# A change to a kernel

A Trainium2 kernel in raw Bass. Each change is traced through the code before it is run; then its result is given, and at the end why.

## The inputs

From the reference program:

~~~python
D_MODEL = 1024
BATCH = 1
SEQ = 256
DEPTH = 1
CHUNK = 64
D_MIX = D_MODEL
N_GROUPS = 4
GROUP_W = D_MIX // N_GROUPS
HEAD_DIM = 64
FOX_HEADS = GROUP_W // HEAD_DIM
FOX_DH = HEAD_DIM
Q_BLOCK = 128
FOX_BIAS_INIT = 2.0
GDN_HEADS = GROUP_W // HEAD_DIM
GDN_DK = HEAD_DIM
GDN_DV = HEAD_DIM
GDN_CONV = 4
HG_HEADS = GROUP_W // HEAD_DIM
HG_DK = HEAD_DIM
HG_DV = HEAD_DIM
HG_KW = HG_HEADS * HG_DK
GLA_HEADS = GROUP_W // HEAD_DIM
GLA_DV = HEAD_DIM
GLA_DK = HEAD_DIM // 2
GLA_KW = GLA_HEADS * GLA_DK
GLA_RANK = 16
GLA_NORM = 16.0
LA_BLOCK = 16
D_FF = ((8 * D_MODEL // 3 + 255) // 256) * 256
FFN_CONV = 3
EPS = 1e-6
IN_SIZES = (
    3 * GROUP_W, FOX_HEADS,
    3 * GROUP_W, GDN_HEADS, GDN_HEADS, GROUP_W,
    HG_KW, HG_KW, GROUP_W, GROUP_W,
    2 * GLA_KW, GROUP_W, GLA_RANK, GROUP_W,
)
IN_COLS = sum(IN_SIZES)
DEPTH_2 = 2
N_A_LAYERS = DEPTH_2 // 2
N_B_LAYERS = DEPTH_2 - N_A_LAYERS
CONV_WIDTH = 3
N_HEADS = 8
HEAD_DIM_2 = D_MODEL // (2 * N_HEADS)
def setup_inputs(seed=0):
    out = dict(first_inputs(seed))
    for name, value in second_inputs(seed + 1).items():
        if name != "x":
            out[name + "_2"] = value
    return out
def setup_inputs(seed=0):
    import zlib
    import numpy as np
    out = dict(_drawn_inputs(seed))
    spreads = {}
    factors = {'fox_b_f': 67.952, 'gla_b_gk': 3.324, 'ffn_conv_b': 2.87, 'g_pre_ple_2': 4.64}
    for name, (base, spread) in spreads.items():
        noise = np.random.default_rng([zlib.crc32(name.encode()), seed]).standard_normal(out[name].shape)
        drawn = base * np.exp(spread * noise) if base else spread * noise
        out[name] = jnp.asarray(drawn.astype(out[name].dtype))
    for name, factor in factors.items():
        out[name] = (out[name] * factor).astype(out[name].dtype)
    return out
~~~

## The kernel

This version passes the check below. Parts that the changes do not touch are left out, as marked.

~~~python
import math
from contextlib import ExitStack
import numpy as np
import concourse.bass as bass
from concourse import mybir
F = mybir.dt.float32
R = mybir.dt.float32r
I32 = mybir.dt.int32
ALU = mybir.AluOpType
ACT = mybir.ActivationFunctionType
AX = mybir.AxisListType.X
P = 128
TOK = 256
TT = TOK // P
D = 1024
KC = D // P
BLK = 2048
RING = 3
EPS = 1e-6
# ... lines 20 to 47 left out
MASK = {n: i for i, n in enumerate(MASKS)}
# ... lines 49 to 60 left out
    N_ROW += _n
PREP = ("norm1", "norm2", "pre_mix0", "pre_ffn0", "pre_ple0", "kv", "pre_ffn1", "pre_ple1")
ATT_ORDER = (("k", 0), ("k", 1), ("q", 0), ("q", 1), ("k", 2), ("q", 2), ("v", 0), ("k", 3), ("q", 3),
# ... lines 64 to 69 stand in the diff
def low_base(f):
    return WIDE * f + SC_WIDE * (f > 0)
ONCE = {
# ... lines 73 to 93 left out
def build(nc, weights, small_in, x_in, masks_in, ident_in, channel_in, row_in, w_gk_in, p_in, table_in,
# ... lines 95 to 98 left out
    with ExitStack() as ctx:
        sems = {}
        def sem(name):
            if name not in sems:
                sems[name] = ctx.enter_context(nc.semaphore(name))
            return sems[name]
# ... lines 105 to 110 left out
        xn = sb("xn", [P, TT, D])
# ... lines 112 to 209 left out
        PS = ctx.enter_context(nc.psum_tensor("PS", [P, 8, 512], F))
        sq4 = xn.rearrange("p t n -> p (t n)").rearrange("p (b n) -> p b n", b=4)
# ... lines 212 to 214 left out
        def operand_of(p):
            return {"kv": (act_hi, act_lo), "pre_ple1": (last_hi, last_lo)}.get(PREP[p], (h_hi, h_lo))
# ... lines 217 to 227 left out
        low = place([P, 2, TOK])
# ... lines 229 to 237 left out
        r_x = place([P, TOK + 4])
# ... lines 239 to 254 left out
        att_stat = [place([P, 16]) for _ in range(2)]
# ... lines 256 to 295 left out
        def rows_of_chunk(c):
            return slice(c * CHUNK, (c + 1) * CHUNK)
# ... lines 298 to 300 left out
        QUARTERS = [slice(HALF * q, HALF * (q + 1)) for q in range(4)]
# ... lines 302 to 315 left out
        bank_summed, x_chunk = sem("bank_summed"), sem("x_chunk")
# ... lines 317 to 321 left out
        def bank_sum(u, i):
            return sum(SUMS_OF_ROW[:u]) + i
        def y_square(q, i):
            return sum(SQUARES_OF_POST[:q]) + i
        def y_sum(q, i=1):
# ... lines 327 to 333 stand in the diff
            return KC * (p + (p > 5)) + c + 1
        block = ctx.enter_context(nc.Block())
        @block.sync
        def _(sp):
            sp.dma_start(channel[:, 0:KC], channel_in[:, 0:KC]).then_inc(sem("gains_loaded"), 16)
            for b in range(4):
                sp.dma_start(x[:, 2 * b:2 * b + 2, :], x_in[:, 2 * b:2 * b + 2, :]).then_inc(sem(f"x_loaded{b}"), 16)
                quarter = slice(b * BLK // 4, (b + 1) * BLK // 4)
# ... lines 342 to 345 left out
            for half, done in enumerate((sem("half_loaded"), raw_loaded[2])):
                part = slice(half * BLK // 2, (half + 1) * BLK // 2)
                sp.dma_start(raw[:, 2, part], weights[1][:, part]).then_inc(done, 16)
# ... lines 349 to 353 left out
            def weights_in_pieces(n):
                sp.wait_ge(lo_ready, n - RING + 1)
                for piece in range(3):
                    rows = slice(32 * piece, 32 * piece + 32)
# ... lines 358 to 380 left out
            for b in range(4):
                t, half = divmod(b, 2)
                sp.wait_ge(x_chunk, 7 * KC + b + 1)
                sp.dma_start(out[t * P:(t + 1) * P, half * 512:(half + 1) * 512], by_quarter[:, b, :]).then_inc(sem("stored"), 16)
            sp.wait_ge(sem("stored"), 16 * 4)
        @block.gpsimd
        def _(pool):
            own, count = sem("pool_own"), [0]
            def link(ins):
                count[0] += 1
                ins.then_inc(own, 1)
                pool.wait_ge(own, count[0])
            pool.memset(eps[:, :], EPS).then_inc(once("eps_set")[0], 1)
# ... lines 394 to 396 left out
            link(pool.memset(table, NEG))
# ... lines 398 to 406 left out
            toeplitz = bass.AP(tensor=bias_by_key.tensor, offset=P - 1, ap=[[PER_KEY - 1, P], [N_DIST, N_HEADS], [1, TOK]])
            pool.dma_start(bias_t, toeplitz).then_inc(sem("bias_loaded"), 16)
            pool.wait_ge(sem("p_split"), 1)
# ... lines 410 to 415 stand in the diff
                return pe.matmul(o, lhs, rhs, start=start, stop=stop)
            def block_ready(n):
                pe.wait_ge(hi_ready, n + 1)
                pe.wait_ge(lo_ready, n + 1)
            def columns(n0, slot, bank, operand, channel_major=True, middle=(), chunks=None):
                block_ready(n0)
                a_hi, a_lo = operand
                for f in range(2):
# ... lines 424 to 426 left out
                    for k in range(KC):
# ... lines 428 to 436 left out
                        else:
                            tok = slice(f * P, (f + 1) * P)
                            at = slice(k * 256, (k + 1) * 256)
# ... lines 440 to 456 left out
            def columns_by_chunk(p, n0, banks, operand):
                a_hi, a_lo = operand
                high, low = [(k, 0) for k in range(KC)], [(k, 1) for k in range(KC)]
# ... lines 460 to 486 left out
            def columns_by_part(n0, bank, low_last, middle, chunks=None):
                slot = n0 % RING
                def part(w, lo, first=False, last=False):
# ... lines 490 to 502 left out
                if low_last:
# ... lines 504 to 506 left out
                    part(w_hi, True, last=True).then_inc(block_used, 1)
                else:
# ... lines 509 to 511 left out
                    part(w_lo, False, last=True).then_inc(block_used, 1)
            def channel_rows(n0, slot, operand, k0, first, final, bank_of=lambda c: c // 2, signal=True, at_chunk=None,
# ... lines 514 to 516 left out
                for c in order:
# ... lines 518 to 526 left out
                    if final and signal and c in signals:
                        last.then_inc(bank_summed, 1)
                last.then_inc(block_used, 1)
            def last_rows(n, operand, q, k0=6):
                def seven(c):
                    if c == 7:
                        pe.wait_ge(sem("y_squares"), y_square(q, 1))
                channel_rows(n, n % RING, operand, k0, False, True, at_chunk=seven, order=SIX_FIRST, signals=(6, 1, 3, 5))
# ... lines 535 to 550 left out
            def mean_of_y(q):
                o = PS[:, 7, 0:TOK]
                pe.wait_ge(sem("y_sum"), y_sum(q))
# ... lines 554 to 557 left out
                pe.wait_ge(sem("y_squares"), y_square(q, 5))
                add(o, ones[:, :], sq4[:, 3, TOK:512])
                pe.wait_ge(sem("y_sum"), y_sum(q, 2))
# ... lines 561 to 565 left out
            def mean_of_products(q):
                pe.wait_ge(sem("x_rstd"), 5)
                o = PS[:, 7, 0:TOK]
                chunk = lambda c: sq4[:, c // 2, (c % 2) * TOK:(c % 2 + 1) * TOK]
                for c in range(KC):
                    if c < 6:
                        pe.wait_ge(sem("y_squares"), y_square(q, c // 2 + 1))
                    else:
                        pe.wait_ge(sem("last_y_squares"), c - 5)
# ... lines 575 to 586 stand in the diff
                            last = add(o, lo, w_hi[:, slot, at])
                        if low:
                            last = add(o, hi, w_lo[:, slot, at], False, final and kk == 1)
                    return last
                n = STEP["ple_proj1"]
                block_ready(n)
                for b in range(4):
                    if b == 1:
                        mean_of_y(q)
                    if b == 3:
                        pe.wait_ge(sem("y_rstd"), q + 1)
                    last = token_major(n % RING, (p_hi, p_lo), 0, b, 4 + b, True, True)
                last.then_inc(block_used, 1)
                n = STEP["ple_gate1"]
                gate = lambda j, b: token_major((n + j) % RING, operand_of(p + 1), 2 * j, b, b, j == 0, j == 3)
                for j in range(2):
# ... lines 603 to 605 left out
                    for b in range(4):
                        if j == 0:
                            pe.wait_ge(sem("y_scaled"), T_PARTS * q + 2 + b)
                        last = gate(j, b)
# ... lines 610 to 616 left out
                def turn_x(b):
                    t, half = divmod(b, 2)
                    for c in range(4):
                        last = pe.transpose(PS[:, 4 + b, c * P:(c + 1) * P], x[:, 4 * half + c, t * P:(t + 1) * P], ident[:, :])
# ... lines 621 to 625 left out
                for b in range(2):
                    token_major((n + 2) % RING, operand_of(p + 1), 4, b, b, False, False, low=False)
                pe.wait_ge(lo_ready, n + 3)
                for b in range(2):
                    token_major((n + 2) % RING, operand_of(p + 1), 4, b, b, False, False, high=False)
                block_ready(n + 3)
                gate(3, 0).then_inc(bank_summed, 1)
                gate(3, 1).then_inc(bank_summed, 1)
                mean_by_token()
                gate(2, 2)
                pe.wait_ge(sem("x_rstd"), p + 2)
                pe.wait_ge(sem("proj_copied"), 5)
# ... lines 638 to 645 stand in the diff
                        at = (j % 2) * TOK + t * P
                        last = pe.transpose(PS[:, 4 + j // 2, at:at + P], xn[:, t, j * P:(j + 1) * P], ident[:, :])
                        if t == TT - 1 and j % 2:
                            last.then_inc(sem("mixed_turned"), 1)
            def gates():
# ... lines 651 to 653 left out
                mm(o[:, 0:8], mask("blk_tri"), th(gd))
                mm(o[:, 8:16], mask("blk_after"), th(gd))
                for c in range(2):
# ... lines 657 to 662 stand in the diff
                    at = slice(k * SMALL, (k + 1) * SMALL)
                    o = PS[0:SMALL, 7, 0:TOK]
                    add(o, w_hi[:, 0, at], h_hi[:, k, :], k == 0)
                    add(o, w_lo[:, 0, at], h_hi[:, k, :])
                    last = add(o, w_hi[:, 0, at], h_lo[:, k, :], False, k == KC - 1)
                    if k == KC - 1:
                        last.then_inc(block_used, 1)
                for k in range(KC):
                    if k % 2 == 0 and k < 6:
                        pe.wait_ge(sem("quarter_lo"), k // 2 + 1)
                    for lo in range(2):
# ... lines 674 to 677 left out
                        for f in range(2):
                            at = slice(k * 256 + f * P, k * 256 + (f + 1) * P)
                            o = PS[:, 5, f * TOK:(f + 1) * TOK]
# ... lines 681 to 691 stand in the diff
                pe.wait_ge(sem("proj_bank_read0"), 1)
                for t in range(TT):
                    last = pe.transpose(PS[:, 1, t * SMALL:(t + 1) * SMALL], small_t[:, t * P:(t + 1) * P],
# ... lines 695 to 702 left out
            def project(n, f, ks=range(KC)):
# ... lines 704 to 712 left out
                tok = slice(f * P, (f + 1) * P)
                if low_last:
                    last = project_by_part(n, f, slot, bank)
                for k in () if low_last else ks:
# ... lines 717 to 723 left out
                    else:
                        at = slice(k * 256, (k + 1) * 256)
# ... lines 726 to 731 left out
            def project_by_part(n, f, slot, bank):
                channel_major = MIX_ORDER[n] in CHANNEL_MAJOR
                o = PS[:, bank, f * TOK:(f + 1) * TOK]
                def product(w, h, k, first, final):
                    if channel_major:
                        at = k * 256 + f * P
                        return add(o, w[:, slot, at:at + P], h[:, k, :], first, final)
                    return add(o, h[:, k, f * P:(f + 1) * P], w[:, slot, k * 256:(k + 1) * 256], first, final)
# ... lines 740 to 749 left out
            def gdn_tokens(parts, ready):
                pe.wait_ge(sem("gk_read"), 1)
                pe.wait_ge(sem("gdn_convolved"), ready)
                for s in parts:
                    for t in range(TT):
                        for f in range(2):
                            last = pe.transpose(PS[:, s, t * TOK + f * P:t * TOK + (f + 1) * P],
                                                chm[:, 2 * s + f, t * P:(t + 1) * P], ident[:, :])
                last.then_inc(sem("gdn_token_major"), 1)
# ... lines 759 to 833 left out
            def gdn_state_in(c):
                t, half = divmod(c, 2)
# ... lines 836 to 847 left out
            def gdn_state_out(c):
                t, half = divmod(c, 2)
# ... lines 850 to 911 left out
            def la_exponents(k, part):
# ... lines 913 to 919 left out
                for t in range(TT):
                    first, second = MASK["e1"] + 2 * k, MASK["tri"] if k == 3 and t == 1 else MASK["e1"] + 2 * k + 1
# ... lines 922 to 927 left out
                last.then_inc(sem("hg_exps" if part == 0 else "gla_exps"), 1)
# ... lines 929 to 997 left out
            project(3, 0)
            project(3, 1)
# ... lines 1000 to 1007 stand in the diff
            project(6, 1)
            gdn_channels()
# ... lines 1010 to 1115 left out
            def ffn_and_ple(layer, p, q):
# ... lines 1117 to 1121 left out
                def mean_and_last_chunks(c):
                    if c == 2:
                        mean_of_y(q)
                    if c == 6:
                        pe.wait_ge(sem("y_rstd"), q + 1)
# ... lines 1127 to 1225 left out
        def _(act):
            own, count = sem("act_own"), [0]
            def mark(ins):
                count[0] += 1
                ins.then_inc(own, 1)
            def link(ins):
                mark(ins)
                act.wait_ge(own, count[0])
# ... lines 1234 to 1241 left out
            def prepare(p, splits_between=()):
                hi = operand_of(p)[0]
                for b in range(4):
# ... lines 1245 to 1248 left out
                    act.activation(sq4[:, b, :], flat(x[:, 2 * b:2 * b + 2, :]), ACT.Square).then_inc(sem("x_squares"), 1)
                    for n in splits_between[b:b + 1]:
                        ahead(n)
            def prepare_led(p, query=lambda c: None):
                hi, row = operand_of(p)[0], KC * (p - 1)
                def high(c, updates):
                    act.wait_ge(x_chunk, row + updates)
                    act.activation(hi[:, c, :], x[:, c, :], ACT.Identity, scale=ch(PREP[p], c)).then_inc(hi_chunk, 1)
                def square(b, updates):
                    act.wait_ge(x_chunk, row + updates)
                    act.activation(sq4[:, b, :], flat(x[:, 2 * b:2 * b + 2, :]), ACT.Square).then_inc(sem("x_squares"), 1)
# ... lines 1260 to 1277 left out
            def first_chunks():
                for b in range(4):
# ... lines 1280 to 1290 left out
                    act.activation(sq4[:, b, :], flat(x[:, 2 * b:2 * b + 2, :]), ACT.Square).then_inc(sem("x_squares"), 1)
# ... lines 1292 to 1310 left out
            def squares_of_y(u, q, n_used):
                act.wait_ge(bank_summed, bank_sum(u, 1))
                act.activation(sq4[:, 3, 0:TOK], PS[:, 3, 0:TOK], ACT.Square).then_inc(sem("y_squares"), 1)
                for b in range(3):
                    act.wait_ge(bank_summed, bank_sum(u, b + 2))
                    act.activation(sq4[:, b, :], PS[:, b, :], ACT.Square).then_inc(sem("y_squares"), 1)
                act.wait_ge(block_used, n_used)
                act.activation(sq4[:, 3, TOK:512], PS[:, 3, TOK:512], ACT.Square).then_inc(sem("y_squares"), 1)
# ... lines 1319 to 1323 left out
            def rstd_y(q):
                act.wait_ge(sem("y_ms"), q + 1)
                link(act.activation(r_y, PS[:, 7, 0:TOK], ACT.Ln, scale=1.0 / D, bias=eps[:, :]))
                act.activation(r_y, r_y, ACT.Exp, scale=-0.5).then_inc(sem("y_rstd"), 1)
# ... lines 1328 to 1353 left out
            def gates():
# ... lines 1355 to 1365 left out
                act.activation(beta, small[:, :, 24:28], ACT.Exp, scale=-1.0).then_inc(once("gates_exp")[0], 1)
# ... lines 1367 to 1378 left out
            def log_sigmoid(dst, k):
# ... lines 1380 to 1382 left out
                act.activation(s, s, ACT.Ln, bias=1.0).then_inc(sem("logits_ln"), 1)
# ... lines 1384 to 1395 left out
            def gdn_squares():
                act.wait_ge(sem("gdn_token_major"), 1)
                act.wait_ge(sem("gk_read"), 1)
                act.activation(sq, PS[:, 0:2, :].rearrange("p b n -> p (b n)"), ACT.Square).then_inc(once("gdn_squares")[0], 1)
            def rstd16(ready, done, scale, n=16):
# ... lines 1401 to 1403 left out
                act.activation(s, s, ACT.Exp, scale=-0.5).then_inc(once(done)[0], 1)
# ... lines 1405 to 1408 left out
            def gdn_grams():
                act.wait_ge(*once("decay_logs"))
                act.activation(flat(dec_t), PS[:, 2, :], ACT.Exp).then_inc(once("decay")[0], 1)
# ... lines 1412 to 1433 left out
            def heads_rstd(k):
# ... lines 1435 to 1437 left out
                act.activation(s, s, ACT.Exp, scale=-0.5).then_inc(sem("group_rstd"), 1)
# ... lines 1439 to 1456 left out
            def fox_exps(r):
                act.wait_ge(sem("fox_max"), 2 * (r + 1))
                for hh in range(2):
                    h = 2 * r + hh
                    act.activation(probs0[:, h, :], PS[:, 6 + hh, 2 * P:3 * P], ACT.Exp, bias=stat[:, 24 + h:25 + h],
                                   accum_out=stat[:, 32 + h:33 + h]).then_inc(sem("fox_probs"), 1)
                    act.activation(probs1[:, h, :], PS[:, 6 + hh, 0:TOK], ACT.Exp, bias=stat[:, 28 + h:29 + h],
                                   accum_out=stat[:, 36 + h:37 + h]).then_inc(sem("fox_probs"), 1)
# ... lines 1465 to 1468 left out
            def la_keys():
                act.wait_ge(sem("hg_keys_log"), 1)
                z = tokm[:, :, TOKM["hg_f"], :]
                act.activation(z, z, ACT.Exp).then_inc(sem("hg_keys"), 1)
# ... lines 1473 to 1572 left out
            def ffn(f, p):
# ... lines 1574 to 1584 left out
                def low_part(bank, n_used, copied):
# ... lines 1586 to 1588 left out
                    act.activation(low, PS[:, bank:bank + 2, TOK:512], ACT.Copy).then_inc(sem("low_copied"), 1)
                def gate(q):
                    act.wait_ge(sem("gate_read"), q + (PAIRS * f + 1))
                    last_tap(y_gate, z_gate, q, 0, sem("gate_last_tap"))
# ... lines 1593 to 1640 left out
            def low_part(bank, n_used, copied):
                act.wait_ge(block_used, n_used)
                act.wait_ge(sem("parts_added"), copied - 1)
                act.activation(low, PS[:, bank:bank + 2, TOK:512], ACT.Copy).then_inc(sem("low_copied"), 1)
# ... lines 1645 to 1676 left out
            def ffn_and_ple(layer, p, q):
# ... lines 1678 to 1683 left out
                if layer == 1:
# ... lines 1685 to 1687 left out
                    rstd_x(p + 1, 4, r_x[:, TOK:TOK + 4])
# ... lines 1689 to 1695 left out
                rstd_x(p + 1, 7, r_x[:, 0:TOK])
                act.preload_act_table_set("sigmoid_and_others")
                z = (s_gate, hidden, y_gate, y_up)
                def sigmoid(part):
                    act.wait_ge(sem("ple_z"), part + 1)
                    v = flat(z[part]) if part < 3 else z[3][:, part - 3, :]
                    act.activation(v, v, ACT.Sigmoid).then_inc(sem("gate_sigmoid"), 1)
# ... lines 1703 to 1712 left out
            def proj_copy(b):
                act.activation(by_quarter[:, b, :], PS[:, 4 + b, :], ACT.Copy).then_inc(sem("proj_copied"), 1)
            def last_products(q):
                z = (s_gate, hidden, y_gate, y_up)
                def gate_sigmoid(b):
# ... lines 1718 to 1745 stand in the diff
            ffn_and_ple(0, 3, 1)
            def query_hi(c):
                act.activation(h_hi[:, c, :], x[:, c, :], ACT.Identity, scale=ch("pre_mix1", c)).then_inc(sem("query_hi"), 1)
# ... lines 1749 to 1751 left out
            def soften(h):
                act.wait_ge(sem("logits_read"), h + 1)
                a, l1, l0 = att_stat[h % 2], lg1[h % 2], lg0[h % 2]
                for m in range(2):
                    act.activation(l1[:, m, :], l1[:, m, :], ACT.Exp, scale=-1.0, bias=a[:, m:m + 1], accum_out=a[:, 4 + m:5 + m])
                    ins = act.activation(l0[:, m, :], l0[:, m, :], ACT.Exp, scale=-1.0, bias=a[:, 2 + m:3 + m],
                                         accum_out=a[:, 6 + m:7 + m])
# ... lines 1759 to 1765 left out
            def values(j):
                idx = ATT_ORDER.index(("v", j))
                act.wait_ge(block_used, a0 + idx + 1)
                for t in range(TT):
                    ins = act.activation(v_tok[:, t, 256 * j:256 * j + 256], PS[:, ATT_BANK[idx], t * 256:(t + 1) * 256], ACT.Copy,
                                         scale=r_x[:, TOK + 2 * t:TOK + 2 * t + 1])
                ins.then_inc(sem("v_read"), 1)
            def head_squares(j):
                act.wait_ge(sem("heads_out"), j + 1)
                act.activation(head_sq[:, j % 2, 0, :], PS[:, (2, 2, 5, 4)[j], :], ACT.Square)
                act.activation(sq4[:, j, :], PS[:, (2, 2, 5, 4)[j], :], ACT.Square).then_inc(sem("head_squares"), 1)
            def head_rstd(j):
                act.wait_ge(sem("head_ms"), j + 1)
                s = sq4[:, j, :]
                link(act.activation(s, PS[:, (3, 3, 6, 7)[j], :], ACT.Ln, scale=1.0 / P, bias=eps[:, :]))
                act.activation(s, s, ACT.Exp, scale=-0.5).then_inc(sem("head_rstd"), 1)
# ... lines 1782 to 1788 left out
            rstd_x(5, 6, r_x)
            ahead(a0 + 2)
            act.wait_ge(sem("lambda_sums"), 1)
            act.activation(lam[:, 0:2], lam[:, 0:2], ACT.Exp).then_inc(once("lambda_exps")[0], 1)
# ... lines 1793 to 1843 left out
        def _(dve):
            own, count = sem("dve_own"), [0]
            def mark(ins):
                count[0] += 1
                ins.then_inc(own, 1)
            def settle():
                dve.wait_ge(own, count[0])
            def link(ins):
                mark(ins)
                settle()
# ... lines 1854 to 1856 left out
            tt, ts, stt = dve.tensor_tensor, dve.tensor_scalar, dve.scalar_tensor_tensor
# ... lines 1858 to 1925 left out
            def gates():
# ... lines 1927 to 1935 left out
                ts(gd, ngd, -1.0, None, ALU.mult).then_inc(once("gates_ready")[0], 1)
# ... lines 1937 to 2047 left out
            def gdn_state_in(c):
                t, half = divmod(c, 2)
# ... lines 2050 to 2058 left out
            def gdn_state_out(c):
                t, half = divmod(c, 2)
# ... lines 2061 to 2097 left out
            def gate_gains(first, n):
                dve.wait_ge(sem("gates_silu"), 1 if first == 0 else 2)
# ... lines 2100 to 2142 left out
            def la_keys():
# ... lines 2144 to 2148 left out
                ts(z, z, -1.0, None, ALU.mult).then_inc(sem("hg_keys_log"), 1)
# ... lines 2150 to 2159 left out
            def la_all():
# ... lines 2161 to 2166 left out
                def operand(lv):
# ... lines 2168 to 2209 left out
            def half_lo(n, half):
                dve.wait_ge(hi_ready, n + 1)
                part = slice(half * BLK // 2, (half + 1) * BLK // 2)
# ... lines 2213 to 2285 left out
            def chunk_done(u, c, n_used):
                if c < 6:
                    dve.wait_ge(bank_summed, bank_sum(u, c // 2 + 1))
# ... lines 2289 to 2311 left out
            def add_post(u, q, y, banks_first=False, between=None):
                scaled, done = sem("y_scaled"), [T_PARTS * q]
                dve.wait_ge(sem("y_rstd"), q + 1)
                def scale(b, half=None):
                    if half is None:
                        tt(y_scaled[b], y(b), units(r_y, 2), ALU.mult).then_inc(scaled, 1)
                    else:
                        tt(y_scaled[b][:, half, :], y(b)[:, half, :], r_y, ALU.mult).then_inc(scaled, 1)
# ... lines 2320 to 2371 left out
            def led_chunks(u, q, y, scale, update):
                scaled, hi = sem("y_scaled"), operand_of(u + 1)[0]
                def early(c, gain, prepared):
                    dve.wait_ge(scaled, T_PARTS * q + c + 1)
                    stt(hi[:, c, :], y_scaled[0][:, c, :], gain, prepared, ALU.mult, ALU.add).then_inc(hi_chunk, 1)
# ... lines 2377 to 2382 left out
                def update_half(c):
                    settle()
                    stt(x[:, c, :], y_scaled[c // 2][:, 0, :], ch("post", KC * q + c), x[:, c, :], ALU.mult, ALU.add).then_inc(x_chunk, 1)
# ... lines 2386 to 2409 left out
            def sum_of_y(q):
                done = sem("y_sum")
                if q in (0, 3):
                    dve.wait_ge(sem("y_squares"), y_square(q, 3))
                    link(tt(sum_y, sq4[:, 0, :], sq4[:, 1, :], ALU.add))
                    link(tt(sum_y[:, 0:TOK], sum_y[:, 0:TOK], sum_y[:, TOK:512], ALU.add))
                    tt(sum_y[:, 0:TOK], sum_y[:, 0:TOK], sq4[:, 3, 0:TOK], ALU.add).then_inc(done, 1)
                    dve.wait_ge(sem("y_squares"), y_square(q, 4))
                    tt(sum_y[:, TOK:512], sq4[:, 2, 0:TOK], sq4[:, 2, TOK:512], ALU.add).then_inc(done, 1)
                    return
                total, bank_2 = sum_y[:, 0:TOK], sum_y[:, TOK:512]
                dve.wait_ge(sem("y_squares"), y_square(q, 3))
# ... lines 2422 to 2424 left out
                dve.wait_ge(sem("y_squares"), y_square(q, 4))
                link(tt(bank_2, sq4[:, 2, 0:TOK], sq4[:, 2, TOK:512], ALU.add))
                link(tt(total, total, bank_2, ALU.add))
                dve.wait_ge(sem("y_squares"), y_square(q, 5))
                tt(total, total, sq4[:, 3, TOK:512], ALU.add).then_inc(done, 1)
# ... lines 2430 to 2439 left out
            def ffn(f, p):
# ... lines 2441 to 2444 left out
                def read(z, bank, done, q, n_used):
                    dve.wait_ge(block_used, n_used)
                    tt(z, pair(bank), units(r_x[:, 0:TOK], 2), ALU.mult).then_inc(done, 1)
                    dve.wait_ge(done, q + (PAIRS * f + 1))
                def read_wide(z, bank, done, q, n_used, copied):
                    dve.wait_ge(block_used, n_used)
                    dve.wait_ge(sem("low_copied"), copied)
                    tt(z, PS[:, bank:bank + 2, 0:TOK], low, ALU.add).then_inc(sem("parts_added"), 1)
                    dve.wait_ge(sem("parts_added"), copied)
                    tt(z, z, units(r_x[:, 0:TOK], 2), ALU.mult).then_inc(done, 1)
                    dve.wait_ge(done, q + (PAIRS * f + 1))
                def gate(q):
                    dve.wait_ge(sem("gate_last_tap"), q + (PAIRS * f + 1))
                    older_taps(y_gate, z_gate, lambda tap: 2 * q + (conv + tap * 2 * FT),
                               (sem("first_taps"), 4 * q + (4 * PAIRS * f + 2))).then_inc(sem("gate_convolved"), 1)
# ... lines 2460 to 2469 left out
                def triple(q, n_base, step, i, odd):
                    read_wide(z_gate, 4, sem("gate_read"), q, n_base + 1 + step * i, 2 * q + (low_base(f) - 4))
                    split_of(n_base + 3, step, i)
                    gate(q)
                    read_wide(z_up, 6, sem("up_read"), q, n_base + 2 + step * i, 2 * q + (low_base(f) - 3))
# ... lines 2475 to 2512 left out
            def add_parts(z, bank, n_used, copied):
                dve.wait_ge(block_used, n_used)
                dve.wait_ge(sem("low_copied"), copied)
                tt(z, PS[:, bank:bank + 2, 0:TOK], low, ALU.add).then_inc(sem("parts_added"), 1)
# ... lines 2517 to 2560 left out
            def ffn_and_ple(layer, p, q):
# ... lines 2562 to 2575 left out
                def read(b, half=None):
                    c = 2 * b + 1 if half is None else 2 * b + half
                    chunk_done(row, c, n + 4)
                    if half is None:
                        ins = tt(z[b], pair(b), units(r_x[:, 0:TOK], 2), ALU.mult)
                    else:
                        ins = tt(z[b][:, half, :], pair(b)[:, half, :], r_x[:, 0:TOK], ALU.mult)
                    ins.then_inc(sem("ple_z"), 1)
                def product(b, half=None):
                    dve.wait_ge(sem("gate_sigmoid"), 5 * layer + (b + 1 if half is None else b + half + 1))
                    if half is None:
                        ins = tt(prod[:, 2 * b:2 * b + 2, :], z[b], pair(4 + b), ALU.mult)
                    else:
                        ins = tt(prod[:, 6 + half, :], z[b][:, half, :], proj_67[:, half * TOK:(half + 1) * TOK], ALU.mult)
                    ins.then_inc(sem("ple_product"), 1)
# ... lines 2591 to 2594 left out
                def last_square(half):
                    dve.wait_ge(sem("ple_product"), 4 + half)
                    v = prod[:, 6 + half, :]
                    tt(sq4[:, 3, half * TOK:(half + 1) * TOK], v, v, ALU.mult).then_inc(sem("last_y_squares"), 1)
# ... lines 2599 to 2604 left out
                product(0)
                read(2)
                product(1)
                read(3, 0)
                read(3, 1)
                product(2)
                product(3, 0)
                product(3, 1)
                last_square(0)
                last_square(1)
                ahead(n + 3)
                add_post(row, q + 1, lambda b: prod[:, 2 * b:2 * b + 2, :])
            def last_products(z, q):
                quarter = lambda v: v.rearrange("p c n -> p (c n)")
# ... lines 2619 to 2636 stand in the diff
                dve.wait_ge(sem("table_loaded"), 48)
                product(0)
                product(1)
# ... lines 2640 to 2652 stand in the diff
                dve.wait_ge(sem("query_hi"), c + 1)
                stt(h_lo[:, c, :], x[:, c, :], ch("pre_mix1", c), h_hi[:, c, :].bitcast(F), ALU.mult, ALU.subtract) \
                    .then_inc(lo_chunk, 1)
            def lambda_sums():
                lv4 = rows("lambda", 256).rearrange("p (a b d) -> p a b d", a=2, b=2)
                lj = lg1[0].rearrange("p a n -> p (a n)")[:, 0:P].rearrange("p (a d) -> p a d", a=2)
                link(tt(lj, lv4[:, :, 0, :], lv4[:, :, 1, :], ALU.mult))
                dve.tensor_reduce(lam[:, 0:2], lj, AX, ALU.add).then_inc(sem("lambda_sums"), 1)
            def lambda_minus():
                dve.wait_ge(*once("lambda_exps"))
                link(tt(lam[:, 2:3], lam[:, 1:2], lam[:, 0:1], ALU.subtract))
                link(ts(lam[:, 3:4], lam[:, 2:3], -LAMBDA_INIT, None, ALU.add))
            a0 = STEP["att"]
            def keys(j):
                idx = ATT_ORDER.index(("k", j))
                dve.wait_ge(block_used, a0 + idx + 1)
                tt(k_t[:, 2 * j:2 * j + 2, :], pair(ATT_BANK[idx]), units(r_x[:, 0:TOK], 2), ALU.mult).then_inc(sem("kq_read"), 1)
            def queries(j):
                idx = ATT_ORDER.index(("q", j))
                dve.wait_ge(block_used, a0 + idx + 1)
                stt(q_t[:, 2 * j:2 * j + 2, :], pair(ATT_BANK[idx]), DH ** -0.5, units(r_x[:, 0:TOK], 2), ALU.mult, ALU.mult) \
                    .then_inc(sem("kq_read"), 1)
            def head(h):
                a, l1, l0 = att_stat[h % 2], lg1[h % 2], lg0[h % 2]
# ... lines 2677 to 2687 left out
            def combine(h):
                a, l1, l0 = att_stat[h % 2], lg1[h % 2], lg0[h % 2]
# ... lines 2690 to 2692 left out
                link(dve.reciprocal(a[:, 8:12], a[:, 4:8]))
                mark(tt(a[:, 9:12:2], a[:, 9:12:2], lam[:, 3:4].to_broadcast([P, 2]), ALU.mult))
                mark(ts(l1[:, 0, :], l1[:, 0, :], a[:, 8:9], None, ALU.mult))
                mark(ts(l0[:, 0, :], l0[:, 0, :], a[:, 10:11], None, ALU.mult))
# ... lines 2697 to 2701 left out
            def head_norm(j):
                dve.wait_ge(sem("head_rstd"), j + 1)
                stt(q_t[:, 2 * j:2 * j + 2, :], pair((2, 2, 5, 4)[j]), 1.0 - LAMBDA_INIT,
                    sq4[:, j, :].rearrange("p (c n) -> p c n", c=2), ALU.mult, ALU.mult).then_inc(sem("heads_normed"), 1)
# ... lines 2706 to 2770 left out
def column_block(w, c0, n=256):
# ... lines 2772 to 2797 left out
        for part in (1, 2, 0):
# ... lines 2799 to 2859 left out
def kernel(**inputs):
# ... lines 2861 to 2876 left out
    result = nc.dram_tensor("result", (TOK, D), F, kind="ExternalOutput").ap()
# ... lines 2878 to 2880 left out
~~~

## The check

Each version is built for the chip and then run in the instruction-level simulator with its race detector on. The run must end, and the outputs must be finite and agree with the reference within bounds. A version can fail by a data race, a semaphore race, a deadlock, NaN or inf, wrong values, a read of memory that it has not written, or a refusal by the build. The simulator fills memory that was never written with NaN and refuses most reads of bytes that still belong to an earlier tile.

## Change 1, to the kernel above

~~~diff
--- before.py
+++ after.py
@@ -64,6 +64,8 @@
              ("v", 1), ("v", 2), ("v", 3))
 ATT_BANK = (4, 5, 7, 1, 5, 4, 5, 4, 5, 4, 5, 4)
 T_PARTS = 5
+LAST_POST = 5
+ROOT_GUESS = float(0x5F3759DF)
 WIDE = 1 + 2 * (PAIRS - 3)
 SC_WIDE = 9
 SC_BANKS = ((4, 5, 6), (0, 2, 4), (6, 0, 2), (0, 4, 6))
@@ -327,7 +329,8 @@
             return sum(SUMS_OF_POST[:q]) + i
         gain_row = v_tok[:, 0, :]
         by_quarter = prod.rearrange("p c n -> p (c n)").rearrange("p (b n) -> p b n", b=4)
-        sum_of_squares, norm_bias, norm_r = (att_stat[0][:, a:b] for a, b in ((0, 4), (4, 6), (6, 8)))
+        sum_of_squares, norm_bias, norm_r = (att_stat[0][:, a:b] for a, b in ((0, 5), (5, 7), (7, 9)))
+        mean_square, half_square, root, step = (att_stat[0][:, a:a + 1] for a in range(9, 13))
         def hi_at(p, c):
             return KC * p + c + 1
         def chunk_at(p, c):
@@ -410,6 +413,18 @@
             pool.dma_start(p_tok, p_in[1]).then_inc(sem("p_loaded"), 16)
             pool.wait_ge(sem("heads_out"), 4)
             pool.dma_start(gain_row, last_gain_in.partition_broadcast(P)).then_inc(sem("table_loaded"), 16)
+            def first_rstd(q):
+                tt, ts = pool.tensor_tensor, pool.tensor_scalar
+                pool.wait_ge(sem("y_sum"), y_sum(q, 1))
+                link(ts(half_square, mean_square, 0.5, None, ALU.mult))
+                for n in range(3):
+                    link(tt(step, root, root, ALU.mult))
+                    link(tt(step, step, half_square, ALU.mult))
+                    link(ts(step, step, -1.0, 1.5, ALU.mult, ALU.add))
+                    if n < 2:
+                        link(tt(root, root, step, ALU.mult))
+                tt(norm_r[:, 0:1], root, step, ALU.mult).then_inc(sem("first_rstd"), 1)
+            first_rstd(LAST_POST)
         @block.tensor
         def _(pe):
             def mm(o, lhs, rhs, start=True, stop=True):
@@ -575,12 +590,13 @@
                     last = add(o, ones[:, :], chunk(c), c == 0, c == KC - 1)
                 last.then_inc(sem("y_ms"), 1)
             def last_layer(p, q):
-                def token_major(slot, operand, k0, b, bank, first, final, high=True, low=True):
+                def token_major(slot, operand, k0, b, bank, first, final, high=True, low=True, columns=(0, 512)):
                     t, half = divmod(b, 2)
                     tok = slice(t * P, (t + 1) * P)
-                    o = PS[:, bank, :]
+                    c0, c1 = columns
+                    o = PS[:, bank, c0:c1]
                     for kk in range(2):
-                        at = slice(kk * D + half * 512, kk * D + (half + 1) * 512)
+                        at = slice(kk * D + half * 512 + c0, kk * D + half * 512 + c1)
                         hi, lo = (a[:, k0 + kk, tok] for a in operand)
                         if high:
                             add(o, hi, w_hi[:, slot, at], first and kk == 0)
@@ -638,8 +654,10 @@
                 for b in range(4):
                     turn_x(b)
                 gate(3, 2).then_inc(bank_summed, 1)
-                gate(2, 3)
-                gate(3, 3).then_inc(bank_summed, 1)
+                for columns in ((0, TOK), (TOK, 512)):
+                    for j in (2, 3):
+                        last = token_major((n + j) % RING, operand_of(p + 1), 2 * j, 3, 3, False, j == 3, columns=columns)
+                    last.then_inc(bank_summed, 1)
             def turn_mixed(banks):
                 for t in range(TT):
                     for j in [2 * b + j for b in banks for j in range(2)]:
@@ -657,6 +675,7 @@
                     last = mm(o[:, 16:32].rearrange("p (t c h) -> p c t h", t=TT, c=2)[:, c], mask(f"ind{c}"), gd)
                 last.then_inc(sem("gate_sums"), 1)
             def first_columns():
+                SMALL_BEHIND = ((), (), (0,), (1,), (2, 3), (4, 5), (6,), (7,))
                 def small_products(k):
                     if k == 0:
                         block_ready(0)
@@ -681,11 +700,8 @@
                             last = add(o, w_hi[:, 1, at], a[:, k, :], k == 0 and f == 0 and lo == 0, k == KC - 1 and lo == 1)
                             if lo == 0:
                                 add(o, w_lo[:, 1, at], a[:, k, :])
-                    if k >= 2 and k < KC - 1:
-                        small_products(k - 2)
-                small_products(KC - 3)
-                small_products(KC - 2)
-                small_products(KC - 1)
+                    for kk in SMALL_BEHIND[k]:
+                        small_products(kk)
                 last.then_inc(block_used, 1)
             def turn_small():
                 pe.wait_ge(sem("ident_and_channel"), 48)
@@ -1000,8 +1016,8 @@
             gates()
             project(4, 0)
             project(4, 1)
+            gdn_tokens((0, 1), 1)
             project(5, 0)
-            gdn_tokens((0, 1), 1)
             project(5, 1)
             gdn_tokens((2,), 2)
             project(6, 0)
@@ -1718,28 +1734,36 @@
                     act.wait_ge(bank_summed, bank_sum(7, b + 1))
                     at = TOK + 2 * (b // 2)
                     act.activation(flat(z[b]), PS[:, b, :], ACT.Sigmoid, scale=r_x[:, at:at + 1]).then_inc(sem("gate_sigmoid"), 1)
+                def last_sigmoid(half):
+                    act.wait_ge(bank_summed, bank_sum(7, 4 + half))
+                    act.activation(z[3][:, half, :], PS[:, 3, half * TOK:(half + 1) * TOK], ACT.Sigmoid,
+                                   scale=r_x[:, TOK + 2:TOK + 3]).then_inc(sem("gate_sigmoid"), 1)
                 def square(b):
                     act.wait_ge(sem("ple_product"), 5 + b + 1)
                     act.activation(sq4[:, b, :], by_quarter[:, b, :], ACT.Square, accum_out=sum_of_squares[:, b:b + 1]) \
                         .then_inc(sem("y_squares"), 1)
-                def rstd(t):
-                    act.wait_ge(sem("y_squares"), y_square(q, 2 * t + 2))
-                    act.wait_ge(sem("y_sum"), y_sum(q, t + 1))
-                    r = norm_r[:, t:t + 1]
-                    link(act.activation(r, sum_of_squares[:, 2 * t + 1:2 * t + 2], ACT.Ln, scale=1.0 / D, bias=norm_bias[:, t:t + 1]))
-                    act.activation(r, r, ACT.Exp, scale=-0.5).then_inc(sem("y_rstd"), 1)
+                def last_square(half):
+                    act.wait_ge(sem("ple_product"), 5 + 4 + half)
+                    part = slice(half * TOK, (half + 1) * TOK)
+                    act.activation(sq4[:, 3, part], by_quarter[:, 3, part], ACT.Square,
+                                   accum_out=sum_of_squares[:, 3 + half:4 + half]).then_inc(sem("y_squares"), 1)
                 act.wait_ge(sem("x_rstd"), 8)
                 gate_sigmoid(0)
                 gate_sigmoid(1)
                 square(0)
                 square(1)
                 gate_sigmoid(2)
+                last_sigmoid(0)
                 square(2)
-                gate_sigmoid(3)
+                last_square(0)
+                last_sigmoid(1)
                 act.preload_act_table_set(TABLES)
-                rstd(0)
-                square(3)
-                rstd(1)
+                last_square(1)
+                act.wait_ge(sem("y_squares"), y_square(q, 5))
+                act.wait_ge(sem("y_sum"), y_sum(q, 2))
+                r = norm_r[:, 1:2]
+                link(act.activation(r, sum_of_squares[:, 4:5], ACT.Ln, scale=1.0 / D, bias=norm_bias[:, 1:2]))
+                act.activation(r, r, ACT.Exp, scale=-0.5).then_inc(sem("y_rstd"), 1)
             def product_squares(b):
                 act.wait_ge(sem("ple_product"), b + 1)
                 act.activation(sq4[:, b, :], flat(prod[:, 2 * b:2 * b + 2, :]), ACT.Square).then_inc(sem("y_squares"), 1)
@@ -2619,18 +2643,39 @@
                 def product(b):
                     dve.wait_ge(sem("gate_sigmoid"), 5 + b + 1)
                     tt(by_quarter[:, b, :], quarter(z[b]), by_quarter[:, b, :], ALU.mult).then_inc(sem("ple_product"), 1)
+                def last_product(half):
+                    dve.wait_ge(sem("gate_sigmoid"), 5 + 4 + half)
+                    part = by_quarter[:, 3, half * TOK:(half + 1) * TOK]
+                    tt(part, z[3][:, half, :], part, ALU.mult).then_inc(sem("ple_product"), 1)
                 def gain(b):
                     dve.wait_ge(sem("ple_product"), 5 + b + 1)
                     mark(tt(quarter(z[b]), by_quarter[:, b, :], gain_row[:, (b % 2) * 512:(b % 2 + 1) * 512], ALU.mult))
+                def last_gain(half):
+                    dve.wait_ge(sem("ple_product"), 5 + 4 + half)
+                    at = slice(half * TOK, (half + 1) * TOK)
+                    mark(tt(z[3][:, half, :], by_quarter[:, 3, at], gain_row[:, 512 + half * TOK:512 + (half + 1) * TOK], ALU.mult))
                 def bias(t):
                     dve.wait_ge(sem("y_squares"), y_square(q, 2 * t + 1))
-                    ts(norm_bias[:, t:t + 1], sum_of_squares[:, 2 * t:2 * t + 1], 1.0 / D, EPS, ALU.mult, ALU.add) \
-                        .then_inc(sem("y_sum"), 1)
+                    ins = ts(norm_bias[:, t:t + 1], sum_of_squares[:, 2 * t:2 * t + 1], 1.0 / D, EPS, ALU.mult, ALU.add)
+                    if t:
+                        link(ins)
+                        dve.wait_ge(sem("y_squares"), y_square(q, 4))
+                        ins = stt(norm_bias[:, 1:2], sum_of_squares[:, 3:4], 1.0 / D, norm_bias[:, 1:2], ALU.mult, ALU.add)
+                        ins.then_inc(sem("y_sum"), 1)
+                    else:
+                        link(ins)
+                def first_guess():
+                    dve.wait_ge(sem("y_squares"), y_square(q, 2))
+                    link(stt(mean_square, sum_of_squares[:, 1:2], 1.0 / D, norm_bias[:, 0:1], ALU.mult, ALU.add))
+                    ts(root.bitcast(I32), mean_square.bitcast(I32), -0.5, ROOT_GUESS, ALU.mult, ALU.add).then_inc(sem("y_sum"), 1)
                 def result(b):
-                    if b % 2 == 0:
+                    if b == 0:
                         settle()
-                        dve.wait_ge(sem("y_rstd"), q + b // 2 + 1)
+                        dve.wait_ge(sem("first_rstd"), 1)
                         dve.wait_ge(sem("mixed_turned"), 4 + 4)
+                    if b == 2:
+                        settle()
+                        dve.wait_ge(sem("y_rstd"), q + 1)
                     stt(by_quarter[:, b, :], quarter(z[b]), norm_r[:, b // 2:b // 2 + 1], PS[:, 4 + b, :], ALU.mult, ALU.add) \
                         .then_inc(x_chunk, 1)
                 dve.wait_ge(sem("proj_copied"), 5)
@@ -2640,13 +2685,18 @@
                 gain(0)
                 bias(0)
                 gain(1)
+                first_guess()
                 product(2)
+                last_product(0)
                 gain(2)
+                last_gain(0)
+                last_product(1)
                 bias(1)
-                product(3)
-                gain(3)
-                for b in range(4):
-                    result(b)
+                result(0)
+                result(1)
+                last_gain(1)
+                result(2)
+                result(3)
             ffn_and_ple(0, 3, 1)
             fold_sum(sum_x)
             for c in range(KC):
~~~

### Trace

1. Hunks in order.
- Constants `LAST_POST = 5` and `ROOT_GUESS` are added.
- The `att_stat[0]` views change: sums 0:5, bias 5:7, r 7:9, and four single columns 9 to 12.
- Pool gains `first_rstd`, which waits on `y_sum` and increments `first_rstd`.
- `token_major` gains `columns`.
- The last gate bank (PS bank 3) is made in two column halves, each with its own `bank_summed` increment.
- `first_columns` spreads `small_products` by the table `SMALL_BEHIND`.
- `gdn_tokens((0, 1), 1)` moves ahead of `project(5, 0)`.
- On ACT, `last_sigmoid` and `last_square` replace quarter 3, and `rstd(0)` goes away.
- On DVE, `last_product`, `last_gain` and `first_guess` arrive, `bias` and `result` change, and the calls are reordered.

2. Views. `att_stat[0]` is `place([P, 16])`. The last column used is 12, so it fits. `sum_of_squares` has 5 columns: 0, 1, 2 from `square`, then 3 and 4 from `last_square`. Sums, bias and r are disjoint. Attention used the same tile earlier, and the DVE chain of the last layer comes well after it.

3. Pool. `first_rstd(LAST_POST)` waits `y_sum(5, 1)`. Does that arrive only once the inputs are ready? `bias(0)` is now linked and no longer increments `y_sum`. `first_guess` waits `y_square(q, 2)`, links the write of `mean_square`, and the write of `root` carries the first increment. The second comes from the last instruction of `bias(1)`. There are thus two increments, as before, both from DVE. On Pool every step is a `link`, so each read follows a completed write; that also meets the need for a semaphore wait between dependent Pool instructions. With n = 0, 1 `root` is updated; at n = 2 the product goes to `norm_r[:, 0:1]`. All operands are SBUF. Closed.

4. The guess. `ts` reads int32 bits, computes -0.5·i + 0x5F3759DF in fp32 and writes int32. The Trainium skill says integer operands are converted and are exact only below 2^24. The rounding here is of the order of a hundred units in the last place, far below the guess's own error of about 3%. Three Newton steps reduce 3e-2 to about 1e-3, then 1e-6, then fp32 level. No wrong values from this.

5. Semaphore counts on the last quarter. `gate_sigmoid` starts at 5; quarters 0, 1, 2 give 6, 7, 8, and the halves give 9 and 10. `last_product` waits 5 + 4 + half = 9, 10. `ple_product` goes likewise: 6, 7, 8, 9, 10, and `last_square(half)`, `last_gain(half)` wait 9 and 10. `y_squares` gets five increments. `bias(1)` waits the third, then after a link the fourth, before reading column 3. ACT waits `y_square(q, 5)` before reading column 4, and `y_sum(q, 2)` before reading `norm_bias[:, 1:2]`. The counts agree.

6. `result`. Results 0 and 1 use `norm_r[:, 0:1]` after `first_rstd` 1, after `settle()`, and after `mixed_turned`. The removed `rstd(0)` took one `y_rstd` increment away; `result(2)` now waits `q + 1` and ACT increments once. `last_gain(1)` is issued before the second `settle()`, so its output in `z[3]` is complete at `result(3)`. `result` overwrites `by_quarter` 0 only after square 0, implied by the chain through `first_guess`. Closed by these waits.

7. `first_columns`. For k = 2, 3, 4, 5, 6, 7 the small products are 0; 1; 2, 3; 4, 5; 6; 7. All eight occur once and ascending, so start at 0 and stop at 7 hold. Each runs after the main products of its own or a later k, which already use that k's high and low chunks. The outer `last` is still the main matmul of k = 7, and small 7 follows it, so the two `block_used` increments keep their order.

8. `gdn_tokens((0, 1), 1)` before `project(5, 0)`. The call waits `gk_read` 1 and `gdn_convolved` 1. Could the first convolution need block 5? Parts 0 and 1 are two blocks' worth, and `ready` 2 is asked only for part 2 after `project(5, 1)`. That suggests blocks ahead of 5 feed parts 0 and 1, but the DVE order and the bank choice in `project` are left out. No finding can rest here.

9. The halves of bank 3 on PE. The first trip, `columns = (0, TOK)`, runs j = 2, 3 into `PS[:, 3, 0:256]`; its last matmul increments `bank_summed` to `bank_sum(7, 4)`. The second trip, `(256, 512)`, issues at once: 2 j × 2 kk × 3 products = 12 matmuls into `PS[:, 3, 256:512]`, with no wait between the trips. The weight slices are right: at half 1, kk 1, c0 256 they give 1792:2048, inside the block. `first` is False throughout, so no bit clearing occurs and the sums stay correct in themselves.

10. The reader. ACT's `last_sigmoid(0)` waits `bank_sum(7, 4)` and then reads `PS[:, 3, 0:TOK]` on all 128 partitions. Is anything holding PE off bank 3 during this read? PE's only statement between the two trips is `last.then_inc(bank_summed, 1)`. No PE wait on `gate_sigmoid` or anything else exists there. `block_ready(n + 3)` and `x_rstd`, `proj_copied` all lie before the first trip. So a ScalarE read of bank 3 and TensorE writes to bank 3, same four quadrants, are unordered.

11. Do different columns excuse this? The Trainium skill's PSUM page says two engines on one bank × quadrant at once raise `PSUM_COLLISION`, disjoint columns included, and that guarding must be by bank. The kernel itself observes that elsewhere: `seven(c)` makes PE wait `y_square(q, 1)` before writing chunk 7, which shares bank 3 with the chunk 6 that ACT squares. The old code for this quarter read bank 3 only after `gate(3, 3)` was complete.

12. Timing of the overlap. Each half is 12 matmuls of 256 columns, about 1.3 µs warm. `gate_sigmoid(2)` waits only on bank 2, signalled before the first half, and takes about 0.7 µs. ACT is therefore normally idle at `bank_sum(7, 4)` and starts reading as PE enters the second half. Overlap is the usual schedule, not a rare one.

13. Remaining place: `last_sigmoid(1)` reads after the final matmul, and no later PE write hits bank 3. DVE does not read bank 3 here. Fine.

14. Weighing. Counts, the Pool chain and the arithmetic hold. The move of `gdn_tokens` cannot be decided from the printed lines. The fault that the printed lines show is the unordered PE write and ACT read of PSUM bank 3. The expected first failure is a data race of the bank-conflict kind in the last layer's gate.

Verdict before the run: it fails with a data race (chance of passing: 14 in 100).

### Result

The version failed with a data race.

~~~text
PsumBankConflict: PSUM bank conflict (core 0): Activation READ(PS) and the earlier PE WRITE(PS) both use PSUM bank 3, partitions 0-31, and nothing orders them: the earlier instruction is PE instruction #7586 and engine Activation is only synchronized with PE instructions through #7574.
Prior Instruction I-6458 :  PE Matmult out=[dt.float32@PS_set+1792:[[4096, 128], [1, 256]]] in=[dt.float32r@w_lo_set+1792:[[6144, 128], [1, 256]], dt.float32r@h_store_set+3712:[[4112, 128], [1, 128]]] start_tensor_calc=False stop_tensor_calc=True tile_size=(128, 128) tile_position=(0, 0)  update:S[bank_summed]++1
Current Instruction I-7980 : ACT Activation wait:S[bank_summed]>=29 out=[dt.float32@arena_set+512:[[24344, 128], [1, 256]]] in=[dt.float32@PS_set+1536:[[4096, 128], [1, 256]], 0, dt.float32@arena_set+7938:[[24344, 128], [1, 1]], 0] func=ActivationFunctionType.Sigmoid  update:S[gate_sigmoid]++1
~~~

## Trying a fix

Step 10 found it: I-6458 (PE #7586, at byte 1792 of bank 3) is a matmul of the second trip, and I-7980 is `last_sigmoid(0)`, ordered only through #7574, twelve matmuls earlier. PE needs a wait for that sigmoid between the trips, which keeps both halves.

~~~diff
--- before.py
+++ after.py
@@ -656,4 +656,6 @@
                 gate(3, 2).then_inc(bank_summed, 1)
                 for columns in ((0, TOK), (TOK, 512)):
+                    if columns[0]:
+                        pe.wait_ge(sem("gate_sigmoid"), 5 + 4)
                     for j in (2, 3):
                         last = token_major((n + j) % RING, operand_of(p + 1), 2 * j, 3, 3, False, j == 3, columns=columns)
~~~

The ninth `gate_sigmoid` increment is that of `last_sigmoid(0)`, so its read is complete before the second trip writes bank 3. Nothing printed that leads to it needs the second trip, so no cycle shows. The tenth increment follows the second trip through `bank_summed`, so the count is unambiguous. The risk left is a second fault behind the first, in the int32 guess, the Pool chain or left-out lines; the printed waits speak against one. Chance of passing: 85 in 100.

The patched version passed the check.

The run confirms the wait on the simulator; it was not run on a chip. The patch cures the fault and keeps both halves, giving up the overlap of PE's second trip with `last_sigmoid(0)`. The cause's "at byte 1792 of bank 3" is false: 1792 counts fp32 elements along the `PS` row, 3 × 512 + 256, thus column 256 of bank 3.

## Why change 1 failed

The deciding rule, from the Trainium skill's PSUM page, is that two engines are kept apart per bank and 32-partition quadrant, not per column. Before the change `gate_sigmoid(3)` waited for the increment of `gate(3, 3)`, PE's last gate write to bank 3. On a chip the unpatched order could give wrong results: the page reports an error and wrong read data for such overlaps. How often they would overlap was not run.

The trace in hindsight. The forecast was right, by the true cause: steps 10 and 11 decided it, and step 9's 12 matmuls match the gap in the message. Step 3's "On Pool every step is a `link`" is not exact: the last product, into `norm_r[:, 0:1]`, increments `first_rstd` instead, which is harmless because no later Pool instruction of `first_rstd` reads it. Step 12's "ACT is therefore normally idle" is an estimate, not run, and it leaves out that `gate_sigmoid(2)` also stands behind `square(0)` and `square(1)` in ACT's order. Step 8 rested on left-out lines. The patched version keeps the earlier `gdn_tokens((0, 1), 1)`, the Pool root, the integer guess and the reordered small products, and it passed with them.

To carry over. When one PSUM bank's result is signalled in column halves so that another engine can start early, check that the producer's later matmuls into that bank wait for the reader; disjoint columns do not separate them.
